# A change to a kernel

A Trainium2 kernel in raw Bass. Each change is traced through the code before it is run; then its result is given, and at the end why.

## The inputs

From the reference program:

~~~python
D_MODEL = 1024
BATCH = 1
SEQ = 256
DEPTH = 1
GRID_W = 64
CTX_LEN = 256
HG_HEADS = 4
HG_DK = 128
HG_DV = 128
GLA_HEADS = 4
GLA_DK = 64
GLA_DV = 128
GLA_GATE_RANK = 16
GLA_GATE_NORM = 16.0
HG_KW = HG_HEADS * HG_DK
HG_VW = HG_HEADS * HG_DV
GLA_KW = GLA_HEADS * GLA_DK
GLA_VW = GLA_HEADS * GLA_DV
D_MIX = HG_VW + GLA_VW
CHUNK = 64
PEER_HEADS = 8
PEER_NKEYS = 128
PEER_EXPERTS = PEER_NKEYS * PEER_NKEYS
PEER_DQ = 256
PEER_TOPK = 16
PEER_BLOCK = 128
ALPHA = (2.0 * DEPTH) ** 0.25
BETA = (8.0 * DEPTH) ** -0.25
EPS = 1e-6
LB_FLOOR = 1e-30
IN_SPLITS = (HG_KW, HG_KW, HG_KW, HG_VW, HG_VW, GLA_KW, GLA_KW, GLA_VW, GLA_VW, GLA_GATE_RANK, GLA_GATE_RANK)
D_IN = sum(IN_SPLITS)
IN_SPLIT_POINTS = [int(p) for p in np.cumsum(IN_SPLITS)[:-1]]
DEPTH_2 = 2
Q_BLOCK = 128
D_MIX_2 = D_MODEL
LRU_WIDTH = D_MIX_2 // 2
LRU_BLOCKS = 8
LRU_BLOCK_W = LRU_WIDTH // LRU_BLOCKS
CONV_W = 4
RG_C = 8.0
ATTN_WIDTH = D_MIX_2 - LRU_WIDTH
DIFF_HEADS = 4
DIFF_DH = DIFF_VDIM // 2
def setup_inputs(seed=0):
    out = dict(first_inputs(seed))
    for name, value in second_inputs(seed + 1).items():
        if name != "x":
            out[name + "_2"] = value
    return out
def setup_inputs(seed=0):
    import zlib
    import numpy as np
    out = dict(_drawn_inputs(seed))
    spreads = {}
    factors = {'ctx': 3.005,
     'c_ctx': 3.117,
     'b_ada': 3.127,
     'b_gk': 8.0,
     'hg_norm': 8.0,
     'gla_norm': 8.0,
     'ln1_g_2': 3.965,
     'ln2_g_2': 2.983,
     'gate_a_b_2': 8.0,
     'gate_x_b_2': 8.0,
     'lam_q1_2': 8.0,
     'lam_k1_2': 4.793,
     'lam_k2_2': 3.232,
     'subln_g_2': 8.0,
     'final_g_2': 2.889}
    for name, (base, spread) in spreads.items():
        noise = np.random.default_rng([zlib.crc32(name.encode()), seed]).standard_normal(out[name].shape)
        drawn = base * np.exp(spread * noise) if base else spread * noise
        out[name] = __import__('jax').numpy.asarray(drawn.astype(out[name].dtype))
    for name, factor in factors.items():
        out[name] = (out[name] * factor).astype(out[name].dtype)
    return out
~~~

## The kernel

This version passes the check below. Parts that the changes do not touch are left out, as marked.

~~~python
import math
from contextlib import ExitStack
import numpy as np
import concourse.bass as bass
from concourse import mybir
F32 = mybir.dt.float32
F32R = mybir.dt.float32r
I32 = mybir.dt.int32
U32 = mybir.dt.uint32
BF16 = mybir.dt.bfloat16
ALU = mybir.AluOpType
ACT = mybir.ActivationFunctionType
AX = mybir.AxisListType
P = 128
D = 1024
C = D // P
N = 256
# ... lines 18 to 40 left out
EXPERTS = 8
# ... lines 42 to 54 left out
    at, out = 0, {}
# ... lines 56 to 63 left out
        self.sem = sem
        self.base = 0
    def at(self, k):
        return self.base + k
    def passed(self, k):
        self.base += k
# ... lines 70 to 76 left out
class Core:
    def __init__(self, nc, ctx):
# ... lines 79 to 82 left out
        self.bank = [ctx.enter_context(nc.psum_tensor(f"bank{i}", [P, 512], F32)) for i in range(8)]
        self.slot = [ctx.enter_context(nc.sbuf_tensor(f"slot{u}", [P, C, P], F32)) for u in range(U)]
        self.landed = [self.count(f"tile_landed_{u}") for u in range(U)]
# ... lines 86 to 88 left out
    def sb(self, ctx, name, shape, dt=F32):
        return ctx.enter_context(self.nc.sbuf_tensor(name, shape, dt))
# ... lines 91 to 105 left out
    def load_tile(self, sp, u, tile):
        sp.dma_start(self.slot[u][:].rearrange("p c m -> p (c m)"), tile).then_inc(self.landed[u].sem, 16)
def project(core, tiles, T, products, evacuate, next_tiles):
    nc = core.nc
    used, free = core.tiles_used, core.bank_free
# ... lines 111 to 113 left out
        def _(sp):
            if rounds > 1:
                with sp.Fori(1, rounds) as i:
                    for u in range(U):
                        sp.wait_ge(used.sem, used.at(1 - U) + i * U + u)
                        core.load_tile(sp, u, tiles(i * U + u))
            for u in range(U):
                sp.wait_ge(used.sem, used.at(T - U + u + 1))
                if next_tiles is not None:
                    core.load_tile(sp, u, next_tiles(u))
        @block.tensor
        def _(pe):
            with pe.Fori(0, rounds) as i:
                for u in range(U):
                    pe.wait_ge(core.landed[u].sem, core.landed[u].at(16) + i * 16)
                    pe.wait_ge(free.sem, free.at(u + 1) + i * U)
                    products(pe, i * U + u, u).then_inc(used.sem, 1)
        @block.vector
        def _(dve):
            with dve.Fori(0, rounds) as i:
                for u in range(U):
                    dve.wait_ge(used.sem, used.at(u + 1) + i * U)
                    evacuate(dve, i * U + u, u).then_inc(free.sem, 1)
# ... lines 137 to 142 left out
        self.source = source
        self.parts = core.sb(ctx, f"{name}_parts", [P, C, 2, n], F32R)
        self.high, self.low = self.parts[:, :, 0, :], self.parts[:, :, 1, :]
        self.made = False
class Halver:
    def __init__(self, core, ctx, name, places=None):
        self.core = core
# ... lines 150 to 158 left out
        core, u = self.core, place % U
# ... lines 160 to 163 left out
    def lower(self, dve, place, i):
        core, slot = self.core, self.core.slot[place % U]
# ... lines 166 to 171 left out
        core, nc = self.core, self.core.nc
# ... lines 173 to 206 left out
    def passed(self, tiles, split_moving):
        self.hi_ready.passed(tiles)
        self.hi_used.passed(tiles + 2)
        self.lo_ready.passed(tiles + 2)
        self.moving_split.passed(C if split_moving else 0)
        self.low_split.passed(C if split_moving else 0)
def project_split(core, halver, tiles, T, split, lo, n, evacuate, next_tiles):
    used, free = core.tiles_used, core.bank_free
    rounds = T // U
    fresh = not split.made
    split.made = True
# ... lines 218 to 220 left out
        def _(sp):
            if rounds > 1:
                with sp.Fori(1, rounds) as i:
                    for u in range(U):
                        halver.reload(sp, u, i, tiles(i * U + u))
            if next_tiles is not None:
                for u in range(U):
                    halver.reload(sp, T + u, 0, next_tiles(u))
        @block.scalar
        def _(act):
            halver.credit(act)
            if fresh:
                halver.split_high(act, split)
            with act.Fori(0, rounds) as i:
                for u in range(U):
                    halver.high(act, u, i)
        @block.tensor
        def _(pe):
            if fresh:
                pe.wait_ge(halver.low_split.sem, halver.low_split.at(C))
            with pe.Fori(0, rounds) as i:
                for u in range(U):
                    pe.wait_ge(free.sem, free.at(u + 1) + i * U)
                    halver.products(pe, u, i, lambda c: core.bank[u][:, 0:n], cut(split.high), cut(split.low))
# ... lines 245 to 284 left out
        def _(pe):
            if centre:
                for c in range(C):
                    last = nc.tensor.matmul(mean[:, 0:n], core.avg[:], x[:, c, 0:n], start=(c == 0), stop=(c == C - 1))
                last.then_inc(mean_ready.sem, 1)
            for c in range(C):
                pe.wait_ge(squared.sem, squared.at(c + 1))
                last = nc.tensor.matmul(var[:, 0:n], core.avg[:], sq[:, c, 0:n], start=(c == 0), stop=(c == C - 1))
            last.then_inc(var_ready.sem, 1)
# ... lines 294 to 332 left out
    shifted.passed(sum(C for g in groups if g[3] is not None))
def kernel_program(nc, a):
    with ExitStack() as ctx:
        core = Core(nc, ctx)
        vec = core.sb(ctx, "vec", [P, NVEC])
        const = core.sb(ctx, "const", [P, 4, P])
        core.avg = core.sb(ctx, "avg", [P, P])
        core.avg_head = core.sb(ctx, "avg_head", [P, P])
        core.zeros = core.sb(ctx, "zeros", [P, P])
        core.vcols = lambda name: vec[:, COLS[name][0]:COLS[name][0] + COLS[name][1]]
        core.col = lambda name, j: vec[:, COLS[name][0] + j:COLS[name][0] + j + 1]
        core.ident = const[:, 0, :]
        core.rot = const[:, 1, :]
        core.iota = const[:, 2, :]
        core.before = const[:, 3, :]
        core.x1 = core.sb(ctx, "x1", [P, C, N])
        core.mod = core.sb(ctx, "mod", [P, 48, 2])
        core.mod2 = core.sb(ctx, "mod2", [P, DEPTH_2 * 48, 1])
        core.c2s = core.sb(ctx, "c2s", [P, C, 1])
        core.gain = core.sb(ctx, "gain", [P, DEPTH_2, 2, C])
        core.rate = core.sb(ctx, "lru_rate", [P, DEPTH_2, 2, 4])
        first_mixer(core, a, vec, const)
        retrieval(core, a)
        core.h = core.sb(ctx, "h", [P, C, N])
# ... lines 357 to 365 left out
def front(core, ctx, a, vec, const):
# ... lines 367 to 372 left out
    V = tile_hi
    def at(name, kb, shape, dt=F32):
        return nc.alloc_sbuf_tensor_at(name, shape, dt, offset=arena + int(kb * KB))
# ... lines 376 to 423 left out
    keys = (k_f, k_b)
# ... lines 425 to 428 left out
    S = core.count
# ... lines 430 to 440 left out
    hi_ready, lo_ready, hi_used, used, emptied = (S(n) for n in (
        "front_tile_high", "front_tile_low", "front_high_used", "front_tiles_used", "front_tiles_emptied"))
# ... lines 443 to 452 left out
    gaps, gaps_b, factors, sided, made, kept = (S(n) for n in (
# ... lines 454 to 475 left out
    with nc.Block() as block:
# ... lines 477 to 529 left out
        def _(act):
            def tile_high(n):
                u = n % SLOTS
                act.wait_ge(core.landed[u].sem, 16 * (n // SLOTS + 1))
# ... lines 534 to 536 left out
                nc.scalar.activation(w_hi[:, n % 2], core.slot[u][:], ACT.Copy).then_inc(hi_ready.sem, 1)
# ... lines 538 to 679 left out
            for d in range(2):
                if d == 0:
                    act.wait_ge(made.sem, LEVELS + 1)
# ... lines 683 to 698 left out
        def _(dve):
            def tile_low(n):
# ... lines 701 to 703 left out
                nc.vector.tensor_tensor(w_lo[:, n % 2], core.slot[n % SLOTS][:], w_hi[:, n % 2].bitcast(F32), ALU.subtract).then_inc(lo_ready.sem, 1)
# ... lines 705 to 724 left out
            def decayed(k):
# ... lines 726 to 728 left out
                nc.vector.tensor_tensor(kd[:, d, i], kd[:, d, i], keys[d][:, s, :, c * CH:c * CH + CH], ALU.mult).then_inc(kd_made.sem, 1)
# ... lines 730 to 762 left out
            def sides(l):
                hh = 1 << l
                dve.wait_ge(factors.sem, 4 * l + 4)
                dve.wait_ge(made.sem, l + 1)
# ... lines 767 to 769 left out
            def keep(k):
                level = LEVELS if k == 0 else k - 1
                dve.wait_ge(made.sem, k + 1)
                if k:
                    dve.wait_ge(kept.sem, 4 * k)
                for g in range(4):
                    nc.vector.copy_predicated(scores[:, 4 * g:4 * g + 4, :], mask[:, level:level + 1, :].broadcast_to([P, 4, P]),
                                              core.bank[4 + g][:, :].rearrange("p (g n) -> p g n", n=P)).then_inc(kept.sem, 1)
# ... lines 778 to 804 left out
            dve.sem_inc(core.bank_free.sem, U)
            dve.sem_inc(core.pair_free.sem, 2)
# ... lines 807 to 940 left out
        def _(pe):
# ... lines 942 to 994 left out
            def whole_tile(n):
                u, w, bank = n % SLOTS, TILES[n], tile_bank(n)
                pe.wait_ge(core.landed[u].sem, 16 * (n // SLOTS + 1))
# ... lines 998 to 1021 left out
            def level(k):
                pe.wait_ge(sided.sem, 4 * k + 1)
                if k:
                    pe.wait_ge(kept.sem, 4 * k)
# ... lines 1026 to 1035 left out
                last.then_inc(made.sem, 1)
            def grow(i, d):
                s, c = met[d][i]
                tt = 2 * s + c
                if i == 0 and d == 0:
                    pe.wait_ge(kt_made.sem, 12)
                    pe.wait_ge(emptied.sem, 24)
                    pe.wait_ge(kept.sem, 4 * (LEVELS + 1))
# ... lines 1044 to 1159 left out
        self.core, self.x, self.out, self.gain, self.shift = core, x, out, gain, shift
# ... lines 1161 to 1183 left out
    def scalar(self, act):
        nc = self.core.nc
        for c in range(C):
            act.wait_ge(self.centred.sem, self.centred.at(c + 1))
            nc.scalar.activation(self.sq[:, c, :], self.xc[:, c, :], ACT.Square).then_inc(self.squared.sem, 1)
        act.wait_ge(self.var_ready.sem, self.var_ready.at(1))
        nc.scalar.activation(self.std[:], self.var, ACT.Sqrt, bias=self.core.col("eps", 0)).then_inc(self.std_ready.sem, 1)
        for c in range(C):
            act.wait_ge(self.scaled.sem, self.scaled.at(c + 1))
            nc.scalar.activation(self.out[:, c, :], self.out[:, c, :], ACT.Identity, bias=self.shift[:, c:c + 1]).then_inc(self.shifted.sem, 1)
    def passed(self):
        for count, k in ((self.mean_ready, 1), (self.centred, C), (self.squared, C), (self.var_ready, 1), (self.std_ready, 1), (self.inverted, 1),
                         (self.scaled, C), (self.shifted, C)):
            count.passed(k)
def mixer_to_query(core, a, mix, h, within, halver, split, qt, keys):
# ... lines 1199 to 1212 left out
    loaded, late_loaded, doubled, used, added = core.count("residual_loaded"), core.count("late_out_loaded"), core.count("residual_scaled"), core.tiles_used, core.count("residual_gated")
# ... lines 1214 to 1222 left out
    split.made = True
# ... lines 1224 to 1229 left out
    with nc.Block() as block:
        @block.sync
        def _(sp):
            sp.dma_start(xl[:], a["x"][:, :, NC:L]).then_inc(loaded.sem, 16)
            sp.dma_start(keys[:], a["keys"]).then_inc(keys_loaded.sem, 16)
# ... lines 1235 to 1247 left out
        def _(pe):
            def lead(n, c):
                if c == 0:
                    pe.wait_ge(core.landed[n].sem, core.landed[n].at(0))
# ... lines 1252 to 1272 left out
            for t in range(C):
                if t < U:
                    pe.wait_ge(core.landed[t].sem, core.landed[t].at(-16))
# ... lines 1276 to 1320 left out
        def _(act):
            def lead_shift(n):
                act.wait_ge(lead_summed.sem, lead_summed.at(2 * n + 2))
                nc.scalar.activation(qt[:, n, :], qt[:, n, :], ACT.Identity, bias=columns[:, n, 2:3]).then_inc(lead_shifted.sem, 1)
            def out_high(t):
                if t < U:
                    act.wait_ge(core.landed[t].sem, core.landed[t].at(-16))
# ... lines 1328 to 1360 left out
        def _(dve):
            def empty(m):
                dve.wait_ge(used.sem, used.at(m + 1))
                nc.vector.tensor_copy(qt[:, U + m, :], bank_of(m)).then_inc(free.sem, 1)
            def lead_scale(n):
                dve.wait_ge(used.sem, lead_used(n + 1))
                nc.vector.tensor_copy(columns[:, n, :], core.bank[n][:, N:N + 3])
                nc.vector.tensor_tensor(qt[:, n, :], core.bank[n][:, 0:N], both_rstd[:], ALU.mult).then_inc(lead_scaled.sem, 1)
                dve.wait_ge(lead_scaled.sem, lead_scaled.at(n + 1))
                for k, rate in enumerate((two.rstd, mean_rstd)):
                    nc.vector.scalar_tensor_tensor(qt[:, n, :], rate[:], columns[:, n, k:k + 1], qt[:, n, :], ALU.mult, ALU.add).then_inc(lead_summed.sem, 1)
# ... lines 1372 to 1450 left out
EARLY_IN_CHOICE = 28
EARLY_IN_SPREAD = 12
EARLY = EARLY_IN_CHOICE + EARLY_IN_SPREAD
STAGES = 3
def retrieval(core, a):
    nc = core.nc
    early = nc.dram_tensor("early_activations", [P, EARLY * N], F32, kind="Internal").ap()
    with ExitStack() as ctx:
        sb = lambda name, shape, dt=F32: core.sb(ctx, name, shape, dt)
        with ExitStack() as cg:
# ... lines 1461 to 1463 left out
            weights = core.sb(cg, "weights", [P, P, N])
            def within(kb, name, shape, dt=F32):
                return nc.alloc_sbuf_tensor_at(name, shape, dt, offset=at + int(kb * 1024))
            with ExitStack() as c1:
                h = split.source = core.sb(c1, "h_whole", [P, C, N])
                stage = core.sb(c1, "early_stage", [P, STAGES, N])
                qt = within(16, "qt", [P, 16, N])
                keys = within(113, "keys", [P, 2, P])
                with ExitStack() as c2:
# ... lines 1473 to 1480 stand in the diff
                     "early_gelu", *(f"early_stored_{k}" for k in range(STAGES)), "keys_marked", "weights_made", "weights_kept",
                     "last_parts_marked",
                     "expert_gelu", "expert_weighed", "weigh_steps", "act_high_made", *(f"ada_landed_{w}" for w in range(4)), "expert_half_kept", "expert_halves_summed", "ada_rows_summed", "strip_ones_set",
                     "strip_sums_kept", "strip_sums_turned")
class Marks:
    B = 8
    BY_VECTOR = 4
    PARTS = 3
    def __init__(self, core, ctx, side):
        self.core = core
        self.rest = side[:, 0:N]
        self.keys = side[:, N:3 * N].bitcast(BF16).rearrange("p (j n o) -> p j n o", j=2, o=2)
        self.numbers = side[:, 3 * N:3 * N + P // 2].bitcast(BF16)
        self.parts = core.sb(ctx, "weight_parts", [P, self.PARTS, N, 2], BF16)
        of_keys = core.sb(ctx, "key_marks", [P, 2, self.B, P], BF16)
        in_slot = core.slot[STAGES][:].rearrange("p c m -> p (c m)").bitcast(BF16).rearrange("p (j b n) -> p j b n", j=2, b=self.B)
        self.of_keys = (of_keys[:], in_slot)
        self.weighted = core.sb(ctx, "weighted_marks", [P, 2, self.PARTS, self.B, P], BF16)
        self.marked, self.last_marked = core.count("keys_marked"), core.count("last_parts_marked")
    def prepare(self):
        self.core.nc.vector.tensor_copy(self.numbers, self.core.iota)
    def take(self, tt, bank, steps, kept):
# ... lines 1503 to 1508 left out
        for part in range(self.PARTS - 1):
            steps.then(vector.tensor_copy(self.parts[:, part, of, :], twice(self.rest[:, of])))
            steps.then(vector.tensor_tensor(self.rest[:, of], self.rest[:, of], self.parts[:, part, of, 0], ALU.subtract))
        vector.tensor_copy(self.parts[:, self.PARTS - 1, of, :], twice(self.rest[:, of])).then_inc(kept.sem, 1)
    def mark(self, dve, k, t0, marked_before):
        vector, B, V = self.core.nc.vector, self.B, self.BY_VECTOR
        of_keys, weighted = self.of_keys[k % 2], self.weighted[:, k % 2]
        pairs = lambda ap: ap.rearrange("p b (n o) -> p b n o", o=2)
        along = lambda ap, b: ap.rearrange("p (x b) o -> p b x o", x=1).broadcast_to([P, b, P // 2, 2])
        numbers = self.numbers.rearrange("p (x n o) -> p x n o", x=1, o=2).broadcast_to([P, B, P // 2, 2])
        for j in (1, 0):
            vector.tensor_tensor(pairs(of_keys[:, j]), numbers, along(self.keys[:, j, bass.ds(t0, B), :], B), ALU.is_equal).then_inc(self.marked.sem, 1)
        dve.wait_ge(self.marked.sem, marked_before + 1)
        for part, b in enumerate((B, B, V)):
            vector.tensor_tensor(pairs(weighted[:, part, 0:b]), pairs(of_keys[:, 1, 0:b]), along(self.parts[:, part, bass.ds(t0, b), :], b), ALU.mult)\
                .then_inc(self.marked.sem, 1)
    def mark_last(self, act, k):
        act.wait_ge(self.marked.sem, self.marked.at(5 * k + 1))
        for j in range(self.BY_VECTOR, self.B):
# ... lines 1528 to 1534 stand in the diff
    LANDINGS = 2 * U
    HALVED = [*range(1, TE - 4, 3)]
    split_tile = [within(4 * k, f"early_split_{k}", [P, C, P], F32R) for k in range(2)]
    landing = core.slot + [within(16 + 4 * k, f"early_landing_{k}", [P, C, P]) for k in range(U)]
    turned_high = within(118, "early_moving_turned", [P, C, N], F32R)
    PLAIN = [n for n in range(TE) if n not in HALVED]
    bank_of = lambda n: core.bank[2 + HALVED.index(n) % 2 if n in HALVED else 4 + PLAIN.index(n) % 4][:, 0:N]
    ENDED = [n for m in range(TE) for n in ([m] if m in PLAIN else []) + ([m - 4] if m - 4 in HALVED else [])]
    places = iter([33, 73])
    at, names = 0, {}
    sets = []
    for tt in range(2):
        at = next(places)
        names = {}
        for name, shape, dt in (("s", [P, 16, P], F32), ("s_rest", [P, 16, P], F32), ("v", [P, HEADS, 2, TOPK], F32), ("vi", [P, HEADS, 2, TOPK], U32),
# ... lines 1550 to 1553 left out
            names[name] = within(at, f"{name}_{tt}", shape, dt)
            at += max(0.25, math.prod(shape[1:]) * (2 if dt is BF16 else 4) / 1024)
        sets.append(names)
    loaded, scored, own, expd, ready, turned, kept, scores_kept = (
        core.count(x) for x in ("keys_loaded", "keys_scored", "choose_vector_steps", "choice_exp", "choice_ready",
                                "choice_turned", "choice_kept", "scores_kept"))
    used, geled = core.tiles_used, core.count("early_gelu")
    stored = [core.count(f"early_stored_{k}") for k in range(STAGES)]
    landings = core.landed + [core.count(f"early_landed_{k}") for k in range(U)]
    moving_turned, highs, high_used = core.count("early_moving_turned"), core.count("early_highs_made"), core.count("early_highs_used")
    rests = [core.fresh(f"early_rest_made_{k}") for k in range(2)]
# ... lines 1565 to 1570 stand in the diff
    def rest_made(engine, n):
        k = HALVED.index(n)
        engine.wait_ge(rests[k % 2].sem, rests[k % 2].at(16 * (k // 2 + 1)))
    with nc.Block() as block:
        @block.sync
        def _(sp):
            def store(e):
                n = ENDED[e]
                sp.wait_ge(geled.sem, geled.at(e + 1))
                sp.dma_start(early[:, n * N:n * N + N], stage[:, e % STAGES, :]).then_inc(stored[e % STAGES].sem, 16)
            def load(n):
                sp.dma_start(landing[n % LANDINGS][:].rearrange("p c m -> p (c m)"), a["peer_u"][n]).then_inc(landings[n % LANDINGS].sem, 16)
            sp.wait_ge(scored.sem, scored.at(8))
            for n in range(U, LANDINGS):
                load(n)
            for e, n in enumerate(ENDED):
# ... lines 1587 to 1589 left out
                    sp.wait_ge(used.sem, used.at(e + 1))
                u = n % LANDINGS
                if n + LANDINGS < TE:
                    load(n + LANDINGS)
# ... lines 1594 to 1599 stand in the diff
                for g in range(4):
                    for j in range(4):
                        t = 4 * g + j
                        last = nc.tensor.matmul(core.bank[4 * (1 - tt) + g][:, j * P:j * P + P], qt[:, t, tt * P:tt * P + P], keys[:, t % 2, :],
                                                start=True, stop=True)
                    last.then_inc(scored.sem, 1)
            def dot(n):
                out = bank_of(n)
                if n in HALVED:
                    k = HALVED.index(n)
                    if k < 2:
                        pe.wait_ge(scores_kept.sem, scores_kept.at(7 + k))
                    else:
                        pe.wait_ge(geled.sem, geled.at(ENDED.index(HALVED[k - 2]) + 1))
# ... lines 1614 to 1622 left out
                else:
                    pe.wait_ge(geled.sem, geled.at(ENDED.index(PLAIN[j - 4]) + 1))
# ... lines 1625 to 1628 left out
            def dot_rest(n):
# ... lines 1630 to 1632 left out
                for c in range(C):
                    last = nc.tensor.matmul(bank_of(n), split_tile[HALVED.index(n) % 2][:, c, :], turned_high[:, c, :], start=False, stop=(c == C - 1))
# ... lines 1635 to 1644 left out
            scores(1)
            for n in range(TE):
                dot(n)
                if n - 4 in HALVED:
# ... lines 1649 to 1654 stand in the diff
            def pick(tt, s, s_rest, v, vi, vif, cand, cand_rest, top, pos, rc, rcf, last_row, abf, hit, out, tot):
                def best(vals, rest, n, outs, idxs):
                    for j in range(n):
                        if n == 16 and j % 4 == 0:
# ... lines 1659 to 1704 left out
            marks.prepare()
# ... lines 1706 to 1708 left out
            for tt in range(2):
                dve.wait_ge(turned.sem, turned.at(tt + 1))
                marks.take(tt, core.bank[tt], steps, kept)
                if tt == 0:
# ... lines 1713 to 1718 stand in the diff
                n = HALVED[k]
                landed(act, n)
                if k >= 2:
                    act.wait_ge(used.sem, used.at(ENDED.index(HALVED[k - 2]) + 1))
                nc.scalar.activation(split_tile[k % 2][:], landing[n % LANDINGS][:], ACT.Copy, scale=-1.0).then_inc(highs.sem, 1)
# ... lines 1724 to 1732 left out
            for e, n in enumerate(ENDED):
                act.wait_ge(used.sem, used.at(e + 1))
                if e >= STAGES:
                    act.wait_ge(stored[e % STAGES].sem, stored[e % STAGES].at(16 * (e // STAGES)))
                nc.scalar.activation(stage[:, e % STAGES, :], bank_of(n), ACT.Gelu_apprx_tanh, scale=-1.0 if n in HALVED else 1.0).then_inc(geled.sem, 1)
                if n in HALVED and HALVED.index(n) + 2 < len(HALVED):
                    tile_high(HALVED.index(n) + 2)
                if e in EXP_AFTER:
                    tt = EXP_AFTER.index(e)
                    act.wait_ge(ready.sem, ready.at(2 * tt + 1))
                    out = sets[tt]["out"]
# ... lines 1744 to 1749 stand in the diff
                pool.wait_ge(high_used.sem, high_used.at(k + 1))
                nc.gpsimd.dma_start(split_tile[k % 2][:].rearrange("p c m -> p (c m)"), landing[n % LANDINGS][:].rearrange("p c m -> p (c m)"), accum_op=ALU.add)\
                    .then_inc(rests[k % 2].sem, 16)
    loaded.passed(16)
    for count, k in ((moving_turned, 1), (highs, len(HALVED)), (high_used, len(HALVED)), (scored, 8), (own, n_own.pop()), (scores_kept, 8), (expd, 2), (ready, 4), (turned, 2), (kept, 2), (used, TE), (geled, TE)):
        count.passed(k)
    for place in range(LANDINGS):
        landings[place].passed(16 * len(range(place, TE, LANDINGS)))
    for k in range(2):
# ... lines 1759 to 1766 stand in the diff
    R = EARLY_IN_SPREAD // STAGES
    made, kept = core.count("weights_made"), core.count("weights_kept")
    marked, last_marked = marks.marked, marks.last_marked
# ... lines 1770 to 1850 stand in the diff
                              core.zeros[:].rearrange("p (o n) -> p o n", o=1).broadcast_to([P, 4, P]), start=True, stop=True)
def zero_banks(core, pe, banks):
    for b in banks:
        core.nc.tensor.matmul(core.bank[b][:, :].rearrange("p (o n) -> p o n", o=4), core.zeros[:], core.zeros[:].rearrange("p (o n) -> p o n", o=1).broadcast_to([P, 4, P]), start=True, stop=False, skip_group_check=True)
def experts(core, ctx, a, weights, split, side, early, within):
    nc = core.nc
    E = EARLY
# ... lines 1858 to 1860 left out
    slots = (side, core.sb(ctx, "ada_slot_1", [P, D]), within(0, "ada_slot_2", [P, D]), within(4, "ada_slot_3", [P, D]))
    acc = (core.sb(ctx, "ada_sums_0", [P, D]), within(8, "ada_sums_1", [P, D]))
    halves = within(12, "expert_low_halves", [P, 2, N])
    half_kept, u_summed = core.count("expert_half_kept"), core.count("expert_halves_summed")
    used = core.tiles_used
    geled, weighed, weigh_steps, act_high = (core.count(n) for n in ("expert_gelu", "expert_weighed", "weigh_steps", "act_high_made"))
    halver = Halver(core, ctx, "expert")
    side_landed = [core.count(f"ada_landed_{w}") for w in range(4)]
    stored = [core.count(f"early_stored_{k}") for k in range(STAGES)]
    summed, column, added = core.count("ada_rows_summed"), core.fresh("ada_columns_made"), core.count("ada_added")
    S = DEPTH_2 * 6
# ... lines 1872 to 1884 left out
    def landings(t):
# ... lines 1886 to 1890 left out
    with nc.Block() as block:
        @block.sync
        def _(sp):
# ... lines 1894 to 1900 left out
            def load_group(g, k):
                sp.dma_start(slots[k][:], early[:, bass.ds(g * (4 * N), 4 * N)]).then_inc(side_landed[k].sem, 16)
# ... lines 1903 to 1911 left out
            for k in range(STAGES):
                sp.wait_ge(stored[k].sem, stored[k].at(0))
# ... lines 1914 to 1926 left out
            for r, tile in enumerate((a["peer_v"][E - 1], a["peer_u"][E + 1], a["peer_v"][E], a["peer_u"][E + 2])):
# ... lines 1928 to 2001 left out
        def _(act):
            high = lambda place, i: halver.high(act, place, i)
            def gelu(w, j, first=False):
                act.wait_ge(used.sem, used.at(1) if first else used.at(E + 2 * w) + j * 4)
                nc.scalar.activation(halves[:, w, :], core.bank[w][:, N:2 * N], ACT.Copy).then_inc(half_kept.sem, 1)
                act.wait_ge(u_summed.sem, u_summed.at(w + 1) + j * 2)
                nc.scalar.activation(act_g[:, w, :], act_g[:, w, :], ACT.Gelu_apprx_tanh).then_inc(geled.sem, 1)
# ... lines 2009 to 2018 left out
            act.sem_inc(geled.sem, 1)
# ... lines 2020 to 2054 left out
        def _(dve):
            lower = lambda place, i: halver.lower(dve, place, i)
            def weigh(w, n, source, tile, i=0):
# ... lines 2058 to 2060 left out
                nc.vector.tensor_tensor(act_g[:, w, :], source, row, ALU.mult).then_inc(weigh_steps.sem, 1)
# ... lines 2062 to 2075 left out
            def add_tile(t):
                g, c, w = t // C, t % C, place_of(t)
                dve.wait_ge(side_landed[w].sem, side_landed[w].at(landings(t)))
# ... lines 2079 to 2090 left out
            def round_(j):
                for w in range(2):
# ... lines 2093 to 2095 left out
                    dve.wait_ge(geled.sem, geled.at(w + 2) + j * 2)
# ... lines 2097 to 2125 left out
            for w in range(2):
                sum_halves(w, 2 * k + w + 1)
                dve.wait_ge(geled.sem, geled.at(w + 2 + 2 * k))
# ... lines 2129 to 2180 left out
    def __init__(self, core, ctx, name, x, out, gain, shift, bank, room, halver=None, split=None, splits=0, rstd=None):
        self.core, self.x, self.out, self.gain, self.shift, self.var = core, x, out, gain, shift, bank[:, 0:N]
        self.halver, self.split, self.splits = halver, split, splits
# ... lines 2184 to 2188 left out
    def tensor(self, pe):
        for c in range(C):
            self.tensor_chunk(pe, c)
# ... lines 2192 to 2196 left out
    def vector(self, dve):
        nc = self.core.nc
        dve.wait_ge(self.std_ready.sem, self.std_ready.at(1))
        nc.vector.reciprocal(self.rstd[:], self.std[:]).then_inc(self.inverted.sem, 1)
        dve.wait_ge(self.inverted.sem, self.inverted.at(1))
        for c in range(C):
            nc.vector.scalar_tensor_tensor(self.out[:, c, :], self.x[:, c, :], self.gain[:, c:c + 1], self.rstd[:], ALU.mult, ALU.mult)\
                .then_inc(self.scaled.sem, 1)
            if self.split is not None and c >= 2:
                self.low(dve, c - 2)
        if self.split is not None:
            self.low(dve, C - 2)
            self.low(dve, C - 1)
    def low(self, dve, c):
        nc, split, halver = self.core.nc, self.split, self.halver
# ... lines 2212 to 2235 left out
    def passed(self):
        for count, k in ((self.squared, C), (self.var_ready, 1), (self.std_ready, 1), (self.inverted, 1), (self.scaled, C),
                         (self.shifted, C if self.split is None else 0)):
            count.passed(k)
        if self.split is not None:
            self.halver.moving_split.passed(C)
            self.halver.low_split.passed(C)
LEAD = 4
class Lead:
    def __init__(self, core, l, at, small):
        self.core = core
# ... lines 2247 to 2249 left out
        self.made, self.rated, self.scaled, self.summed = (core.count(f"lead_{part}") for part in ("made", "rated", "scaled", "summed"))
    def chunk(self, c, x, gain):
        self.core.nc.vector.tensor_scalar(self.moving[:, c, 0:N], x[:, c, :], gain[:, c:c + 1], None, ALU.mult).then_inc(self.made.sem, 1)
    def product(self, pe, n, c, slot, out):
        pe.wait_ge(self.made.sem, self.made.at(1 + c + 1))
# ... lines 2255 to 2259 left out
    def passed(self, rated, summed):
        for count, k in ((self.made, C + 1), (self.rated, rated), (self.scaled, LEAD), (self.summed, summed)):
            count.passed(k)
class FromFeedForward:
    def __init__(self, core, x, first, gate, products, lead, shift):
        self.core, self.x, self.first, self.gate, self.products, self.lead, self.shift = core, x, first, gate, products, lead, shift
        self.added = core.count("ffn_added")
    def tensor(self, pe, leading):
        for c in range(C):
            self.first.tensor_chunk(pe, c)
            leading(c)
    def vector(self, dve):
        nc, lead = self.core.nc, self.lead
        nc.vector.tensor_copy(lead.moving[:, :, N:N + 2], self.shift.rearrange("p (c o) -> p c o", o=1).broadcast_to([P, C, 2])).then_inc(lead.made.sem, 1)
        dve.wait_ge(self.core.tiles_used.sem, self.products)
        for c in range(C):
            nc.vector.scalar_tensor_tensor(self.x[:, c, :], self.core.bank[4 + c // 2][:, (c % 2) * N:(c % 2) * N + N], self.gate[:, c:c + 1],
                                           self.x[:, c, :], ALU.mult, ALU.add).then_inc(self.added.sem, 1)
            if c >= 1:
                self.chunk(dve, c - 1)
        self.chunk(dve, C - 1)
# ... lines 2281 to 2290 left out
    def scalar(self, act):
        self.first.squares(act, lambda c: act.wait_ge(self.added.sem, self.added.at(c + 1)))
    def passed(self):
        self.added.passed(C)
        self.lead.passed(0, 0)
class FromExperts:
    def __init__(self, core, x, first, room, rates, lead, shift, pos):
        self.core, self.x, self.first, self.lead, self.shift, self.pos = core, x, first, lead, shift, pos
# ... lines 2299 to 2308 left out
    def tensor(self, pe, leading):
        core, nc = self.core, self.core.nc
        for half in range(2):
            for tt in range(2):
                kept = (self.kept_0, self.kept_1)[tt]
                pe.wait_ge(kept.sem, kept.at(half + 1))
# ... lines 2315 to 2329 left out
    def vector(self, dve):
        core, nc, x = self.core, self.core.nc, self.x
        for half in range(2):
# ... lines 2333 to 2347 left out
        nc.vector.tensor_tensor(lead.moving[:, :, N], core.gain[:, 0, 0], self.beta, ALU.mult).then_inc(lead.made.sem, 1)
# ... lines 2349 to 2388 left out
        core, nc = self.core, self.core.nc
# ... lines 2390 to 2397 left out
        core, nc, x = self.core, self.core.nc, self.x
        for half in range(2):
# ... lines 2400 to 2415 left out
    def passed(self):
        for count, k in ((self.kept_0, 2), (self.kept_1, 2), (self.turned, 4), (self.joined, C), (self.mean_ready, 1), (self.centred, C), (self.squared, C),
                         (self.var_ready, 1), (self.rooted, 1), (self.inverted, 1), (self.scaled, C), (self.moved, C), (self.gained, 5), (self.rated, 3),
                         (self.rate_steps, 3)):
            count.passed(k)
        self.lead.passed(1, LEAD)
class Positions:
    def __init__(self, core, ctx, a, cos, sin, hide, lam, room):
        self.core, self.a, self.cos, self.sin, self.hide, self.lam = core, a, cos, sin, hide, lam
# ... lines 2425 to 2430 left out
    def sync(self, sp):
        a, sem = self.a, self.loaded.sem
        sp.dma_start(self.row[:], a["pos"].rearrange("(o n) -> o n", o=1).broadcast_to([P, N])).then_inc(sem, 16)
        sp.dma_start(self.col[:], a["pos_cols"]).then_inc(sem, 16)
        sp.dma_start(self.lv[:], a["lam_rows"].broadcast_to([P, DEPTH_2, 4, DH])).then_inc(sem, 16)
# ... lines 2436 to 2450 left out
        for part in (PI_A, PI_B, PI_C):
# ... lines 2452 to 2468 left out
    def scalar(self, act):
        nc = self.core.nc
        act.wait_ge(self.angle.sem, self.angle.at(1))
        nc.scalar.activation(self.sin[:], self.ang[:], ACT.Sin).then_inc(self.done.sem, 1)
        nc.scalar.activation(self.turns[:], self.ang[:], ACT.Abs).then_inc(self.done.sem, 1)
        act.wait_ge(self.done.sem, self.done.at(2))
        nc.scalar.activation(self.cos[:], self.turns[:], ACT.Sin, scale=-1.0, bias=self.core.col("halfpi", 0)).then_inc(self.done.sem, 1)
        act.wait_ge(self.angle.sem, self.angle.at(2))
        nc.scalar.activation(self.ls[:], self.ls[:], ACT.Exp).then_inc(self.done.sem, 1)
    def passed(self):
        for count, k in ((self.loaded, 48), (self.own, self.steps.k), (self.angle, 2), (self.done, 4)):
            count.passed(k)
AHEAD = 6
def mix_layer(core, ctx, a, l, x, mods, cos, sin, hide, lam, next_tiles, router, split, halver, after_rstd):
# ... lines 2483 to 2518 left out
    if ahead:
        early = lambda name, at: nc.alloc_sbuf_tensor_at(f"layer_{l}_next_{name}", [P, C, P], F32R, offset=at)
# ... lines 2521 to 2539 left out
    used = core.tiles_used
# ... lines 2541 to 2544 left out
    with nc.Block() as block:
        @block.sync
        def _(sp):
# ... lines 2548 to 2552 left out
            for n in range(4, T):
                if n - 4 in HALVED:
                    sp.wait_ge(low_made.sem, low_made.at(HALVED.index(n - 4) + 1))
# ... lines 2556 to 2560 left out
            if next_tiles is not None:
                for u in range(U):
                    sp.wait_ge(low_made.sem, low_made.at(HALVED.index(T - U + u) + 1))
# ... lines 2564 to 2568 left out
        def _(pe):
# ... lines 2570 to 2597 left out
            def tile(n):
# ... lines 2599 to 2604 left out
                pe.wait_ge(core.landed[u].sem, core.landed[u].at(16 * (n // U + 1)))
# ... lines 2606 to 2677 left out
            def leading(c):
                if c == 0:
                    pe.wait_ge(core.landed[0].sem, core.landed[0].at(16))
# ... lines 2681 to 2749 left out
        def _(act):
            def tile_high(k):
                n = HALVED[k]
                u = n % U
                act.wait_ge(core.landed[u].sem, core.landed[u].at(16 * (n // U + 1)))
# ... lines 2755 to 2757 left out
                nc.scalar.activation(tile_hi(k), core.slot[u][:], ACT.Copy).then_inc(high_made.sem, 1)
            def next_high(n):
                u = n % U
                act.wait_ge(core.landed[u].sem, core.landed[u].at(16 * (T // U + 1 + n // U)))
                nc.scalar.activation(next_hi[n], core.slot[u][:], ACT.Copy).then_inc(halver.hi_ready.sem, 1)
# ... lines 2763 to 3018 left out
    for part in (opening, first, second, pos):
        if part is not None:
            part.passed()
def feed_forward(core, ctx, gu, down, next_tiles, split, halver, rstd):
# ... lines 3023 to 3030 left out
    used, free = core.tiles_used, core.pair_free
    silued, ready, own, rescaled = core.count("ffn_silu"), core.count("ffn_hidden"), core.count("ffn_vector_steps"), core.count("ffn_rescaled")
    R1, R2 = 2 * FT // U, FT // U
    R = R1 + R2
    with nc.Block() as block:
        @block.sync
        def _(sp):
            for n in range(AHEAD, 2 * U):
                halver.reload(sp, n - U, 1, gu[n % 2, n // 2])
            with sp.Fori(2, R1) as i:
                for u in range(U):
                    halver.reload(sp, u, i, gu[u % 2, i * 2 + u // 2])
            with sp.Fori(0, R2) as i:
                for u in range(U):
                    halver.reload(sp, U * R1 + u, i, down[i * U + u])
            for u in range(U):
                halver.reload(sp, U * R + u, 0, next_tiles(u))
# ... lines 3048 to 3173 left out
def routed_feed_forward(core, ctx, a, x, gate):
# ... lines 3175 to 3184 left out
    hot, weighted = sb("route_hot", [P, 2, 2, EXPERTS]), sb("route_weighted", [P, 2, 2, EXPERTS])
# ... lines 3186 to 3193 left out
    last_added, end_squared, end_var, end_rooted, end_inverted, end_scaled, stored = (core.count(x) for x in (
# ... lines 3195 to 3218 left out
    hi_ready, lo_ready, used = core.count("wide_high_ready"), core.count("wide_low_ready"), core.count("wide_used")
# ... lines 3220 to 3237 left out
    G, UP, Y, TURN = (0, 1), (2, 3), (4, 5), (6, 7)
# ... lines 3239 to 3682 left out
        at, n = COLS[name]
# ... lines 3684 to 3696 left out
    half = np.arange(P) % (DH // 2)
# ... lines 3698 to 3711 left out
    at = np.cumsum([0, 512, 512, 512, 512, 512, 256, 256, 512, 512, 16, 16])
# ... lines 3713 to 3752 left out
~~~

## The check

Each version is built for the chip and then run in the instruction-level simulator with its race detector on. The run must end, and the outputs must be finite and agree with the reference within bounds. A version can fail by a data race, a semaphore race, a deadlock, NaN or inf, wrong values, a read of memory that it has not written, or a refusal by the build. The simulator fills memory that was never written with NaN and refuses most reads of bytes that still belong to an earlier tile.

## Change 1, to the kernel above

~~~diff
--- before.py
+++ after.py
@@ -1473,8 +1473,7 @@
                     mixer_to_query(core, a, core.x1, h, within, Halver(core, c2, "w_query"), split, qt, keys)
                 with ExitStack() as c2:
                     marks = Marks(core, c2, side)
-                    choose(core, a, split, qt, keys, stage, early, within, marks)
-                    spread_weights(core, a, h, marks, weights, stage, early)
+                    choose(core, a, split, qt, keys, stage, early, within, marks, weights)
             experts(core, cg, a, weights, split, side, early, within)
         core.release(*(f"early_landed_{k}" for k in range(U)), "early_moving_turned", "early_highs_made", "early_highs_used",
                      "keys_loaded", "keys_scored", "choose_vector_steps", "choice_exp", "choice_ready", "choice_turned", "choice_kept", "scores_kept",
@@ -1528,7 +1527,7 @@
             t = k * self.B + j
             last = self.core.nc.scalar.activation(self.weighted[:, k % 2, 2, j, :], self.of_keys[k % 2][:, 1, j, :], ACT.Copy, scale=self.rest[:, t:t + 1])
         last.then_inc(self.last_marked.sem, 1)
-def choose(core, a, split, qt, keys, stage, early, within, marks):
+def choose(core, a, split, qt, keys, stage, early, within, marks, weights):
     nc = core.nc
     ordinals = within(114, "ordinals", [P, TOPK, TOPK * HEADS], BF16)
     TE = EARLY_IN_CHOICE
@@ -1565,6 +1564,7 @@
     EXP_AFTER = (9, 21)
     TURN_AFTER = (15, TE - 4)
     MARKS_AFTER = TE - 4
+    spread_sync, spread_vector, spread_scalar, spread_tensor, spread_ended = spread_weights(core, a, split.source, marks, weights, stage, early, LANDINGS)
     def landed(engine, n):
         count = landings[n % LANDINGS]
         engine.wait_ge(count.sem, count.at(16 * (n // LANDINGS + 1)))
@@ -1594,6 +1594,7 @@
                 elif u < STAGES:
                     core.load_tile(sp, u, a["peer_u"][TE + u])
                 store(e)
+            spread_sync(sp)
         @block.tensor
         def _(pe):
             def scores(tt):
@@ -1649,6 +1650,7 @@
                     dot_rest(n - 4)
                 if n in TURN_AFTER:
                     turn(TURN_AFTER.index(n))
+            spread_tensor(pe)
         @block.vector
         def _(dve):
             steps = Steps(dve, own)
@@ -1713,6 +1715,7 @@
                     dve.wait_ge(kept.sem, kept.at(1))
                     marks.mark(dve, 0, 0, marks.marked.at(0))
             n_own.append(steps.k)
+            spread_vector(dve)
         @block.scalar
         def _(act):
             def tile_high(k):
@@ -1744,6 +1747,7 @@
                     nc.scalar.activation(out[:, 2], out[:, 2], ACT.Exp).then_inc(expd.sem, 1)
                 if e == MARKS_AFTER:
                     marks.mark_last(act, 0)
+            spread_scalar(act)
         @block.gpsimd
         def _(pool):
             for k, n in enumerate(HALVED):
@@ -1759,8 +1763,9 @@
         rests[k].passed(16 * len(range(k, len(HALVED), 2)))
     for k in range(STAGES):
         stored[k].passed(16 * len(range(k, TE, STAGES)))
+    spread_ended()
 n_own = []
-def spread_weights(core, a, h, marks, weights, stage, early):
+def spread_weights(core, a, h, marks, weights, stage, early, landings):
     nc = core.nc
     B = marks.B
     G = 8
@@ -1770,81 +1775,83 @@
     used, geled = core.tiles_used, core.count("early_gelu")
     stored = [core.count(f"early_stored_{k}") for k in range(STAGES)]
     assert R * G * B == N
-    with nc.Block() as block:
-        @block.sync
-        def _(sp):
-            def store(i, r):
-                sp.wait_ge(geled.sem, geled.at(r + 1) + i * STAGES)
-                sp.dma_start(early[:, bass.ds(i * (STAGES * N) + (EARLY_IN_CHOICE + r) * N, N)], stage[:, r, :]).then_inc(stored[r].sem, 16)
-            with sp.Fori(0, R - 1) as i:
-                for r in range(STAGES):
-                    sp.wait_ge(used.sem, used.at(r + 1) + i * STAGES)
-                    core.load_tile(sp, r, a["peer_u"][i * STAGES + (EARLY_IN_CHOICE + STAGES + r)])
-                    store(i, r)
+    TE = EARLY_IN_CHOICE
+    stored_before = lambda r: 16 * len(range(r, TE, STAGES))
+    landed_before = lambda r: 16 * len(range(r, TE, landings))
+    def sync(sp):
+        def store(i, r):
+            sp.wait_ge(geled.sem, geled.at(TE + r + 1) + i * STAGES)
+            sp.dma_start(early[:, bass.ds(i * (STAGES * N) + (EARLY_IN_CHOICE + r) * N, N)], stage[:, r, :]).then_inc(stored[r].sem, 16)
+        with sp.Fori(0, R - 1) as i:
             for r in range(STAGES):
-                sp.wait_ge(used.sem, used.at(EARLY_IN_SPREAD - STAGES + r + 1))
-                core.load_tile(sp, r, a["peer_v"][r - 1] if r else a["peer_u"][EARLY])
-                store(R - 1, r)
-            sp.wait_ge(made.sem, made.at(2 * R * G))
-            core.load_tile(sp, STAGES, a["peer_v"][2])
-        @block.vector
-        def _(dve):
-            for k in range(1, G):
-                if k >= 2:
-                    dve.wait_ge(made.sem, made.at(2 * (k - 1)))
-                marks.mark(dve, k, k * B, marked.at(5 * k))
-            with dve.Fori(1, R) as i:
-                for k in range(G):
-                    dve.wait_ge(made.sem, made.at(2 * (k - 1)) + i * (2 * G))
-                    marks.mark(dve, k, i * (G * B) + k * B, marked.at(5 * k) + i * (5 * G))
-        @block.scalar
-        def _(act):
-            def gelu(i, r):
-                act.wait_ge(used.sem, used.at(r + 1) + i * STAGES)
-                act.wait_ge(stored[r].sem, stored[r].at(0) + i * 16)
-                nc.scalar.activation(stage[:, r, :], core.bank[4 + r][:, 0:N], ACT.Gelu_apprx_tanh).then_inc(geled.sem, 1)
-            def keep(g):
-                act.wait_ge(made.sem, made.at(g + 1))
-                nc.scalar.activation(weights[:, :, 4 * g:4 * g + 4], core.bank[g % 4][:, :].rearrange("p (b n) -> p n b", n=P), ACT.Copy)\
-                    .then_inc(kept.sem, 1)
-            for k in range(G * R):
-                keep(2 * k)
-                if k + 1 < G * R:
-                    marks.mark_last(act, k + 1)
-                keep(2 * k + 1)
-                if k % G in (2, 5, 7):
-                    gelu(k // G, (2, 5, 7).index(k % G))
-        @block.tensor
-        def _(pe):
-            def dot_part(i, m):
-                r, c = m // C, m % C
-                if c == 0:
-                    pe.wait_ge(core.landed[r].sem, core.landed[r].at(16) + i * 16)
-                    pe.wait_ge(geled.sem, geled.at(r + 1 - STAGES) + i * STAGES)
-                last = nc.tensor.matmul(core.bank[4 + r][:, 0:N], core.slot[r][:, c, :], h[:, c, :], start=(c == 0), stop=(c == C - 1))
-                if c == C - 1:
-                    last.then_inc(used.sem, 1)
-            pe.sem_inc(kept.sem, 4)
-            with pe.Fori(0, R) as i:
-                for k in range(G):
-                    for m in range(STAGES * C):
-                        if m * G // (STAGES * C) == k:
-                            dot_part(i, m)
-                    pe.wait_ge(marked.sem, marked.at(5 * k + 5) + i * (5 * G))
-                    pe.wait_ge(last_marked.sem, last_marked.at(k + 1) + i * G)
-                    for half in range(2):
-                        g = 2 * k + half
-                        pe.wait_ge(kept.sem, kept.at(g + 1) + i * (2 * G))
-                        for j in range(4):
-                            for part in range(marks.PARTS):
-                                last = nc.tensor.matmul(core.bank[g % 4][:, j * P:j * P + P], marks.weighted[:, k % 2, part, 4 * half + j, :],
-                                                        marks.of_keys[k % 2][:, 0, 4 * half + j, :], start=(part == 0), stop=(part == marks.PARTS - 1))
-                        last.then_inc(made.sem, 1)
-    for c, k in ((marked, 5 * G * R), (last_marked, G * R), (made, 2 * G * R), (kept, 4 + 2 * G * R), (used, EARLY_IN_SPREAD), (geled, EARLY_IN_SPREAD)):
-        c.passed(k)
-    for r in range(STAGES):
-        core.landed[r].passed(16 * R)
-        stored[r].passed(16 * R)
+                sp.wait_ge(used.sem, used.at(TE + r + 1) + i * STAGES)
+                core.load_tile(sp, r, a["peer_u"][i * STAGES + (EARLY_IN_CHOICE + STAGES + r)])
+                store(i, r)
+        for r in range(STAGES):
+            sp.wait_ge(used.sem, used.at(TE + EARLY_IN_SPREAD - STAGES + r + 1))
+            core.load_tile(sp, r, a["peer_v"][r - 1] if r else a["peer_u"][EARLY])
+            store(R - 1, r)
+        sp.wait_ge(made.sem, made.at(2 * R * G))
+        core.load_tile(sp, STAGES, a["peer_v"][2])
+    def vector(dve):
+        dve.wait_ge(used.sem, used.at(TE))
+        for k in range(1, G):
+            if k >= 2:
+                dve.wait_ge(made.sem, made.at(2 * (k - 1)))
+            marks.mark(dve, k, k * B, marked.at(5 * k))
+        with dve.Fori(1, R) as i:
+            for k in range(G):
+                dve.wait_ge(made.sem, made.at(2 * (k - 1)) + i * (2 * G))
+                marks.mark(dve, k, i * (G * B) + k * B, marked.at(5 * k) + i * (5 * G))
+    def scalar(act):
+        def gelu(i, r):
+            act.wait_ge(used.sem, used.at(TE + r + 1) + i * STAGES)
+            act.wait_ge(stored[r].sem, stored[r].at(stored_before(r)) + i * 16)
+            nc.scalar.activation(stage[:, r, :], core.bank[4 + r][:, 0:N], ACT.Gelu_apprx_tanh).then_inc(geled.sem, 1)
+        def keep(g):
+            act.wait_ge(made.sem, made.at(g + 1))
+            nc.scalar.activation(weights[:, :, 4 * g:4 * g + 4], core.bank[g % 4][:, :].rearrange("p (b n) -> p n b", n=P), ACT.Copy)\
+                .then_inc(kept.sem, 1)
+        for k in range(G * R):
+            keep(2 * k)
+            if k + 1 < G * R:
+                marks.mark_last(act, k + 1)
+            keep(2 * k + 1)
+            if k % G in (2, 5, 7):
+                gelu(k // G, (2, 5, 7).index(k % G))
+    def tensor(pe):
+        def dot_part(i, m):
+            r, c = m // C, m % C
+            if c == 0:
+                pe.wait_ge(core.landed[r].sem, core.landed[r].at(landed_before(r) + 16) + i * 16)
+                pe.wait_ge(geled.sem, geled.at(TE + r + 1 - STAGES) + i * STAGES)
+            last = nc.tensor.matmul(core.bank[4 + r][:, 0:N], core.slot[r][:, c, :], h[:, c, :], start=(c == 0), stop=(c == C - 1))
+            if c == C - 1:
+                last.then_inc(used.sem, 1)
+        pe.wait_ge(geled.sem, geled.at(TE - 1))
+        pe.sem_inc(kept.sem, 4)
+        with pe.Fori(0, R) as i:
+            for k in range(G):
+                for m in range(STAGES * C):
+                    if m * G // (STAGES * C) == k:
+                        dot_part(i, m)
+                pe.wait_ge(marked.sem, marked.at(5 * k + 5) + i * (5 * G))
+                pe.wait_ge(last_marked.sem, last_marked.at(k + 1) + i * G)
+                for half in range(2):
+                    g = 2 * k + half
+                    pe.wait_ge(kept.sem, kept.at(g + 1) + i * (2 * G))
+                    for j in range(4):
+                        for part in range(marks.PARTS):
+                            last = nc.tensor.matmul(core.bank[g % 4][:, j * P:j * P + P], marks.weighted[:, k % 2, part, 4 * half + j, :],
+                                                    marks.of_keys[k % 2][:, 0, 4 * half + j, :], start=(part == 0), stop=(part == marks.PARTS - 1))
+                    last.then_inc(made.sem, 1)
+    def ended():
+        for c, k in ((marked, 5 * G * R), (last_marked, G * R), (made, 2 * G * R), (kept, 4 + 2 * G * R), (used, EARLY_IN_SPREAD), (geled, EARLY_IN_SPREAD)):
+            c.passed(k)
+        for r in range(STAGES):
+            core.landed[r].passed(16 * R)
+            stored[r].passed(16 * R)
+    return sync, vector, scalar, tensor, ended
 def idle_products(core, bank, n):
     for i in range(n):
         core.nc.tensor.matmul(core.bank[bank][:, :].rearrange("p (o n) -> p o n", o=4), core.zeros[:],
~~~

### Trace

1. The diff, hunk by hunk.
   - `retrieval`: one call `choose(..., marks, weights)`; the separate `spread_weights` call goes.
   - `choose` signature: gains `weights`.
   - `choose` body: calls `spread_weights(core, a, split.source, marks, weights, stage, early, LANDINGS)` before the block, getting four engine functions and `ended`.
   - sync, tensor, vector and scalar bodies: each appends its spread part. The block boundary between the phases disappears.
   - End: `spread_ended()` runs after choose's `passed` calls.
   - `spread_weights`: offsets `TE` on `used` and `geled`, `stored_before`, `landed_before`. New waits are `used.at(TE)` on Vector and `geled.at(TE - 1)` on Tensor. Touched are banks 0 to 6, slots 0 to 3, `stage`, `weights`, and the mark buffers.

2. Constants. TE = 28, LANDINGS = 8 and STAGES = 3. HALVED is 1, 4, 7, 10, 13, 16, 19, 22, and PLAIN holds 20 tiles. R = 12/3 = 4. The end of ENDED is index 23: tile 24, 24: 25, 25: 26, 26: 22, 27: 27. Banks: tiles 24, 25, 26, 27 (PLAIN indices 16 to 19) use banks 4, 5, 6, 7. Tile 22 (HALVED index 7) uses bank 3.

3. Are the counts right with bases not yet advanced? For `landed[r]`, r = 0 has tiles 0, 8, 16, 24, giving 64. `landed_before + 16` is 80, met by choose's `core.load_tile(sp, u, a["peer_u"][TE + u])`. r = 1 and 2 also give 64. In a middle trip, i = 1 waits 96, for the tile loaded at i = 0. At i = 3 the wait is 128, for the tile loaded at i = 2. `ended()` adds 16*4 after choose's 64. `used` ends at 28 + 12 = 40, and Sync's last wait is `at(28 + 12 - 3 + 3)` = 40. These close. Both phases ask `core.count` for the same names; the body of `count` is left out, but the old code already carried bases from one function to the other by name.

4. Is `stage` reused too early? Choose's index 27 uses stage 0. `stored_before(0)` = 16*10 = 160, and the tenth store on stage 0 is index 27. `stored_before(1)` and `stored_before(2)` = 144, nine stores each. Closed by `act.wait_ge(stored[r].sem, stored[r].at(stored_before(r)) + i * 16)`.

5. Slot 3 doubles as `of_keys[1]`, which `mark(1)` writes. Its last landed tile is 27, and Tensor reads it before `used` reaches 28. `dve.wait_ge(used.sem, used.at(TE))` precedes `mark(1)`. Sync's late load of slot 3 waits `made.at(2 * R * G)` = 64. Closed.

6. Banks 4 to 6 in `dot_part`. r = 0 waits geled 26, and tile 24's Gelu is number 24. r = 1 waits 27 against number 25. r = 2 waits 28 against number 26. Bank 3 held tile 22, whose Gelu is number 27, and `pe.wait_ge(geled.sem, geled.at(TE - 1))` waits 27. Bank 2's last tile, 19, is earlier still. Tile 27's bank 7 is not written by the spread. Closed.

7. `weights` overlays the `within` regions, among them split tiles at 0, landings at 16, `ordinals` at 114, the sets at 33 and 73, and `turned_high` at 118. `keep(0)` writes `weights[:, :, 0:4]`, which strides across the whole 128 KiB. It waits `made.at(1)`. That increment is on a matmul after all of choose's matmuls and both `turn` calls, and the Trainium skill's TensorE page has matmuls start and complete in program order. The high/rest tiles and the landings of the `PLAIN` tiles are consumed by those matmuls; the landings of the `HALVED` tiles are read by Scalar's copies and Pool's DMAs, on which the rest products wait. The second pick feeds `ready`, hence the second turn; its body is partly left out. The visible part of `take` works on `rest` and `parts`, outside this region. No conflict is visible.

8. Vector's own data. `take(1)` writes `parts` for tokens 128 to 255, first read in `mark` at i = 2, t0 = 128. Is there a wait? Its final copy increments choice-`kept` to 2, which Vector does not wait on, but `mark` waits `marked_before + 1`, raised by a later Vector instruction. The Trainium skill's PSUM page calls the VectorE queue strict FIFO, and its VectorE page says one intervening op removes the stale read. Many marks stand between. `keys` is covered likewise by the earlier marks. Closed.

9. Banks 0 and 1 are where the tables are turned: `marks.take(tt, core.bank[tt], steps, kept)`. Vector runs, in order: wait turned 1, take(0) from bank 0, `dve.wait_ge(kept.sem, kept.at(1))`, `mark(0)` raising `marked` to 5, wait turned 2, take(1) from bank 1. So `marked` = 5 is reached before take(1) starts.

10. Tensor's first spread trip: i = 0, k = 0.
   - `pe.wait_ge(geled.sem, geled.at(TE - 1))`: Scalar's Gelus depend on `used`, `stored`, the waits of `tile_high`, `ready.at(1)` at index 9, `ready.at(3)` at index 21 and, through `mark_last` at index 24, `marked.at(1)`. None of these follows take(1).
   - `dot_part` m = 0, 1, 2: waits on landed 80 and geled 26.
   - `marked.at(5)`: met by `mark(0)`, before take(1).
   - `last_marked.at(1)`: from `marks.mark_last(act, 0)` at index 24, needing only `marked.at(1)`.
   - half = 0: g = 0, writes bank 0. take(0) precedes `mark(0)` on Vector, so this bank closes.
   - half = 1: g = 1, waits weights-`kept.at(2)`, already met by Tensor's own `pe.sem_inc(kept.sem, 4)`, then writes `core.bank[1]`, columns 0 to 511.

11. Does anything printed order take(1)'s reads of bank 1 before that write? The choice-`kept` increment to 2 has no printed waiter on Tensor or Scalar. The new Vector wait on `used.at(TE)` stands after take(1) and holds back Vector, not Tensor. `mark(1)` would imply take(1) is done, but Tensor first needs `marked.at(10)` at k = 1, after g = 1 has been written. Tensor's own order puts turn(1) before the write, not the reader. Formerly the block end separated these. The write is unordered with Vector's read. The opening lines of `take` are left out, but its bank argument is the turned data and no wait inside it could hold Tensor. The PSUM page also makes a TensorE write and a VectorE read of one bank and quadrant at once a collision.

12. Later groups: g = 2 and 3 use banks 2 and 3, closed in step 6. g = 4 reuses bank 0 under weights-`kept` 5, which needs `keep(0)`. g = 5 comes under `marked` 15, after take(1). Only g = 1 is exposed. Deadlock check: take(1) needs turned 2, raised before the spread part on Tensor; `mark(1)` needs used 28, also from earlier work. No cycle is found.

13. Weighing. Counts, slots, stage and the overlay close. Bank 1 remains: Tensor's group 1 writes it with no wait that follows Vector's take(1). In a given run Vector might finish first, because tiles 25 to 27 and the rest product of tile 22 lie between, but a detector that demands an ordering should report it. Wrong values are possible if the two overlap in time or if Tensor's write comes first. A data race on PSUM bank 1 is the expected first failure.

Verdict before the run: it fails with a data race (chance of passing: 8 in 100).

### Result

The version failed with a data race.

~~~text
PsumBankConflict: PSUM bank conflict (core 0): PE WRITE(bank1) and the earlier DVE READ(bank1) both use PSUM bank 1, partitions 0-31, and nothing orders them: the earlier instruction is DVE instruction #702 and engine PE is only synchronized with DVE instructions through #699.
Prior Instruction I-4896 : DVE TensorCopy out=[dt.float32@picked_or_ada_set+128:[[1024, 128], [1, 128]]] in=[dt.float32@bank1_set+256:[[512, 128], [1, 128]]]  update:S[level_factors]++1
Current Instruction I-4207 :  PE Matmult wait:S[end_decays_ready]>=R[PE_tmp_4204] out=[dt.float32@bank1_set:[[512, 128], [1, 128]]] in=[dt.bfloat16@key_marks_set+512:[[2048, 128], [1, 128]], dt.bfloat16@weighted_marks_set+512:[[6144, 128], [1, 128]]] start_tensor_calc=True stop_tensor_calc=False tile_size=(128, 128) tile_position=(0, 0) 
~~~

## Trying a fix

Steps 10 and 11 found this fault. PE's matmult into `bank1` is group 1; DVE #702, `TensorCopy` from `bank1_set+256`, is take(1)'s read, while PE is synchronized only through #699. A wait for choice-`kept` 2 before `spread_tensor(pe)` supplies the missing order.

~~~diff
--- before.py
+++ after.py
@@ -1651,4 +1651,5 @@
                 if n in TURN_AFTER:
                     turn(TURN_AFTER.index(n))
+            pe.wait_ge(kept.sem, kept.at(2))
             spread_tensor(pe)
         @block.vector
~~~

The second `take` raises choose's `kept` to 2 in its final copy, after its bank reads, so every spread matmul and every `keep` follows them. take(1) needs only turned 2, raised earlier on Tensor, so no cycle arises. No count changes, since `kept` already passes 2. The wait also guards the overlay that `keep(0)` writes. The remaining risk is a conflict in left-out lines that this early stop hid; a pass is likely. Chance of passing: 87 in 100.

The patched version passed the check.

The pass confirms in the simulator that choice-`kept` 2 supplies the missing order; the patched version was not run on a chip. The patch cures the fault. It gives up some overlap: the first three `dot_part` products, into bank 4, and group 0 wait too, though group 1 alone needed it. Placing the read inside take(1) rests on the left-out opening of `take`. The guard over `keep(0)`'s overlay was not tested alone.

## Why change 1 failed

The rule that decides the case comes from the message, and the Trainium skill's PSUM page agrees: the chip does not arbitrate a TensorE write against a VectorE read in one bank and quadrant. It reports a collision and the reader can get wrong data. Whether they overlap in time was not run. Before the change, the boundary between the two blocks separated them.

The trace in hindsight. Steps 9 to 11 decided it, and they hold. Step 7 rested partly on left-out lines of `pick` and `turn`, step 11 on the unprinted start of `take`. The patched version's pass supports the counts of steps 3 to 6 and the absence of a deadlock in step 12, in the simulator only. It supports step 7's overlay with the added wait in place, since that wait also delays `keep(0)`.

To carry over. When two blocks are joined into one, list for each PSUM bank the last accesses of the first phase, and check that the first access of the second by another engine is ordered after them, by a wait of its own, an earlier wait on its engine or a chain of waits; a credit that an engine gives itself, such as `pe.sem_inc(kept.sem, 4)`, orders nothing against another engine.
